# A change to a kernel

A Trainium2 kernel in raw Bass. Each change is traced through the code before it is run; then its result is given, and at the end why.

## The inputs

From the reference program:

~~~python
D_MODEL = 2048
BATCH = 1
SEQ = 256
DEPTH = 1
GRID_W = 64
CTX_LEN = 256
EPS = 1e-6
RWKV_HEADS = 16
RWKV_HEAD = 64
RWKV_DIM = RWKV_HEADS * RWKV_HEAD
DECAY_LORA = 96
AAA_LORA = 96
GATE_LORA = 256
N_DIR = 2
DECAY_SCALE = math.exp(-0.5)
LNX_EPS = 64e-5
MLA_HEADS = 16
Q_LORA = 512
KV_LORA = 512
QK_NOPE = 128
QK_ROPE = 64
V_HEAD = 128
ROPE_THETA = 10000.0
ATTN_SCALE = (QK_NOPE + QK_ROPE) ** -0.5
Q_BLOCK = 128
D_FF = 5632
CONV_W = 3
N_BRANCH = 2
RWKV_IN = 3 * RWKV_DIM + N_DIR * DECAY_LORA + N_DIR * AAA_LORA + GATE_LORA
MLA_IN = Q_LORA + KV_LORA + QK_ROPE
GATE_IN = N_BRANCH * D_MODEL
D_IN = RWKV_IN + MLA_IN + GATE_IN
RWKV_SPLITS = [RWKV_DIM, 2 * RWKV_DIM, 3 * RWKV_DIM,
               3 * RWKV_DIM + N_DIR * DECAY_LORA,
               3 * RWKV_DIM + N_DIR * (DECAY_LORA + AAA_LORA)]
DEPTH_2 = 2
D_POOL = D_MODEL // 2
D_ATTN = D_MODEL // 2
D_MIX = D_POOL + D_ATTN
POOL_WINDOWS = (2, 4, 8, 16)
N_POOL_GROUPS = len(POOL_WINDOWS)
O_POOL_V = 0
def setup_inputs(seed=0):
    out = dict(first_inputs(seed))
    for name, value in second_inputs(seed + 1).items():
        if name != "x":
            out[name + "_2"] = value
    return out
def setup_inputs(seed=0):
    import zlib
    import numpy as np
    out = dict(_drawn_inputs(seed))
    spreads = {}
    factors = {'norm_mix_pre': 4.66,
     'norm_mix_post': 8.0,
     'norm_ffn_pre': 6.715,
     'norm_ffn_post': 8.0,
     'rwkv_k_k': 46.211,
     'rwkv_k_a': 6.018,
     'rwkv_lnx_w': 38.494,
     'rwkv_lnx_b': 37.079,
     'mla_q_norm': 8.0,
     'mla_kv_norm': 8.0,
     'gate_b': 8.0,
     'ffn_conv_b': 8.0,
     'norm_w_2': 4.159,
     'pool_scale_2': 6.495,
     'q_norm_w_2': 8.0,
     'k_norm_w_2': 8.0,
     'lambda_q1_2': 3.711,
     'lambda_k1_2': 23.709,
     'lambda_k2_2': 7.969,
     'subln_w_2': 42.324}
    for name, (base, spread) in spreads.items():
        noise = np.random.default_rng([zlib.crc32(name.encode()), seed]).standard_normal(out[name].shape)
        drawn = base * np.exp(spread * noise) if base else spread * noise
        out[name] = __import__('jax').numpy.asarray(drawn.astype(out[name].dtype))
    for name, factor in factors.items():
        out[name] = (out[name] * factor).astype(out[name].dtype)
    return out
~~~

## The kernel

This version passes the check below. Parts that the changes do not touch are left out, as marked.

~~~python
from contextlib import ExitStack
import numpy as np
import concourse.bass as bass
from concourse import mybir
F32 = mybir.dt.float32
F32R = mybir.dt.float32r
ACT = mybir.ActivationFunctionType
ALU = mybir.AluOpType
AX = mybir.AxisListType
P = 128
D = 2048
DC = D // P
TOK = 256
T2 = 2 * TOK
N = 512
EPS = 1e-6
RW = 1024
LORA = 96
MLA0 = 3 * RW + 4 * LORA + 256
# ... lines 20 to 29 left out
HL = 4
LA = 3
# ... lines 32 to 38 stand in the diff
for _l in range(2):
    PHASES += [(f"poolv{_l}", 2, 16, 4, 3), (f"qkv{_l}", 2, 48, 12, 9), (f"poolg{_l}", 2, 16, 4, 3),
# ... lines 41 to 50 left out
C0, B0, D1 = _bases()
# ... lines 52 to 54 left out
RED_MID = RED_EARLY + 8 * RED_GATE + 4 * RED_WOUT
RED_ALL = RED_MID + 10 * RED_FFN
# ... lines 57 to 64 left out
VCOLS = _o
# ... lines 66 to 68 left out
COFF, _o = {}, 0
for _n, _w in CONST:
# ... lines 71 to 76 stand in the diff
    HOFF[_n] = _o
    _o += _w
# ... lines 79 to 81 left out
def constants():
# ... lines 83 to 98 left out
    put("eps", np.tile(np.array([[EPS, LNX_EPS]], np.float32), (P, 1)))
# ... lines 100 to 102 left out
    rot = np.zeros((P, P), np.float32)
# ... lines 104 to 118 left out
    first = [masks[0], masks[0].T]
# ... lines 120 to 129 left out
def head_constants():
    c = np.zeros((P, HCOLS), np.float32)
    half, row = np.arange(P) // 64, np.arange(P) % 32
    for i, n in enumerate("qk"):
        c[np.arange(P), HOFF["sum_" + n] + 2 * i + half] = 1
        c[:, HOFF["spread_" + n]:HOFF["spread_" + n] + P] = row[:, None] == 2 * i + half[None, :]
    c[:, HOFF["sum_o"]] = 1
    c[:, HOFF["spread_o"]:HOFF["spread_o"] + P] = (row == 0)[:, None]
    return c
def at(labels, label, it=0, base=0):
# ... lines 140 to 142 left out
        self.eng, self.sem, self.n, self.it, self.per, self.n0 = eng, sem, 0, 0, 0, 0
    def then(self, ins):
        ins.then_inc(self.sem, 1)
        self.n += 1
        self.eng.wait_ge(self.sem, self.it * self.per + self.n)
    def loop(self, it, per):
        self.it, self.per, self.n0 = it, per, self.n
# ... lines 150 to 152 left out
        self.it, self.per = 0, 0
def build(nc, A, out):
    ctx = ExitStack()
    with ctx:
        def sem(name):
            return ctx.enter_context(nc.semaphore(name))
        SBUF0 = 16512
        def sb(name, shape, kb, dt=F32):
            return nc.alloc_sbuf_tensor_at(name, shape, dt, offset=SBUF0 + int(kb * 1024))
        psum = ctx.enter_context(nc.psum_tensor("psum", [P, 8, 512], F32))
        PS = [psum[:, i, :] for i in range(8)]
        raw = sb("raw", [P, RAW, 2, N], 0)
        whi = sb("whi", [P, HL, N], 16, F32R)
        wlo = sb("wlo", [P, HL, N], 24, F32R)
# ... lines 167 to 173 stand in the diff
        vec = sb("vec", [P, VCOLS], 64.75)
        mod1 = sb("mod1", [P, 96, 2], 67)
        mod2 = sb("mod2", [P, 96, 2], 67.75)
        gain = sb("gain", [P, DC, 2], 68.5)
        cT = sb("cT", [P, 2, DC, 2], 68.75)
# ... lines 179 to 181 left out
        smx = sb("smx", [P, 16], 69.375)
# ... lines 183 to 193 stand in the diff
        cqlo = sb("cqlo", [P, 4, TOK], D0 + 84, F32R)
        kpe = sb("kpe", [P, T2], D0 + 88)
        oT = sb("oT", [P, 16, TOK], D0 + 90)
        ckv = sb("ckv", [P, 4, T2], D0 + 106)
        cq = sb("cq", [P, 4, TOK], D0 + 114)
        nsq1 = sb("nsq1", [P, 2, T2], D0 + 118)
        nrs1 = sb("nrs1", [P, T2], D0 + 122)
        nap1 = sb("nap1", [P, 3, T2], D0 + 124)
        ropet = sb("ropet", [P, 2, TOK], D0 + 135)
# ... lines 203 to 207 left out
        qpad = sb("qpad", [P, 2, TOK], D0 + 117)
# ... lines 209 to 277 left out
        x1 = sb("x1", [P, DC, TOK], D0 + 88)
# ... lines 279 to 281 left out
        ge = sb("ge", [P, 4, TOK], D0 + 4.25)
# ... lines 283 to 289 stand in the diff
        nrs6 = sb("nrs6", [P, T2], D0 + 74)
# ... lines 291 to 305 left out
        stmp = sb("stmp", [P, 2, T2], D0 + 96)
# ... lines 307 to 313 stand in the diff
        def H(name, rows=slice(0, P)):
            return hcon[rows, HOFF[name]:HOFF[name] + dict(HEAD_CONST)[name]]
        def V(name, i=0, n=1):
            return vec[:, VOFF[name] + i:VOFF[name] + i + n]
        def Vd(name, i, n=1):
            return vec[:, bass.ds(VOFF[name] + i, n)]
# ... lines 320 to 326 stand in the diff
        w_used = sem("w_used")
# ... lines 328 to 334 stand in the diff
        mod_ready = sem("mod_ready")
        sc_zero = sem("sc_zero")
        red_in = [sem(f"red_in{i}") for i in range(2)]
        red_done = sem("red_done")
        cond_in = sem("cond_in")
        cond_ready = sem("cond_ready")
# ... lines 341 to 348 stand in the diff
        n_f32 = sem("n_f32")
        n_hi = sem("n_hi")
        n_lo = sem("n_lo")
        dve_own = sem("dve_own")
        act_own = sem("act_own")
        mla_pe = sem("mla_pe")
# ... lines 355 to 361 stand in the diff
        MLA_ACT = ["exp0", "exp1", "exp2", "pT0", "exp3", "pT1", "pT2", "pT3"]
# ... lines 363 to 398 left out
        x1_in = sem("x1_in")
# ... lines 400 to 406 left out
        crow_in = sem("crow_in")
# ... lines 408 to 417 left out
        sg_done = sem("sg_done")
# ... lines 419 to 425 stand in the diff
        QK_HEADS = [0, 4, 1, 5, 2, 6, 3, 7]
# ... lines 427 to 447 left out
        nsq_of = [nsq0, nsq1, nsq1, nsq3, nsq3, nsq3, nsq6, nsq6]
        nrs_of = [nrs0, nrs1, nrs2, nrs3, nrs3, nrs3, nrs6, nrs6]
# ... lines 450 to 456 stand in the diff
        x2_keep = nc.dram_tensor("x2_keep", (P, DC, T2), F32, kind="Internal").ap()
        block = ctx.enter_context(nc.Block())
        @block.sync
        def _(sp):
            def seg(view, c0, lc0, nch):
                for r in range(nch // 2):
                    lc = lc0 + 2 * r
                    src = view(r)
                    c = c0 + lc
                    if not isinstance(c, int) or c >= 2 * RAW:
# ... lines 467 to 494 stand in the diff
                seg(cols(A["w_uq"], cq_, 384), C0["mla"] + it * 8, 4, 4)
            with sp.Fori(0, 4) as it:
                col = sp.snap(it * N + RW)
                seg(cols(w_in, col), C0["kv"] + it * 16, 0, 16)
            with sp.Fori(0, 2) as it:
                col = sp.snap(it * N)
# ... lines 501 to 503 left out
            with sp.Fori(0, 8) as it:
                col = sp.snap(it * N + GATE0)
                seg(cols(w_in, col), C0["gate"] + it * 16, 0, 16)
            for name, w in (("rproj", "w_rwkv_proj"), ("mproj", "w_mla_proj"), ("wout", "w_out")):
                n = 8 if name == "rproj" else 16
                with sp.Fori(0, 4) as it:
                    col = sp.snap(it * N)
# ... lines 511 to 517 left out
            with sp.Fori(0, 10) as it:
                c = C0["ffn"] + it * 48
                col, r0, r1 = sp.snap(it * N + N), sp.snap(it * N), sp.snap(it * N + 256)
# ... lines 521 to 524 left out
            for l in range(2):
                w = A["w_in_2"][l]
                def pairs(name, col0):
                    with sp.Fori(0, 2) as it:
                        col = sp.snap(it * N + col0)
                        seg(cols(w, col), C0[f"{name}{l}"] + it * 16, 0, 16)
                pairs("poolv", 0)
                with sp.Fori(0, 2) as it:
                    c = C0[f"qkv{l}"] + it * 48
                    cq_, ck, cv = sp.snap(it * N + 2048), sp.snap(it * N + 3072), sp.snap(it * N + 4096)
                    for i, col in enumerate((cq_, ck, cv)):
                        seg(cols(w, col), c, 16 * i, 16)
                pairs("poolg", 1024)
                pairs("attng", 5120)
# ... lines 539 to 553 stand in the diff
                        pool.wait_ge(red_done, 2 * m - 2)
                    pool.dma_start(red_raw[m % 2][:, :], A["w_adaT"][m // 2 * P:m // 2 * P + P, m % 2 * HALF:m % 2 * HALF + HALF]).then_inc(red_in[m % 2], 16)
            def ada_half(w, col, it, j, kh):
                c = 8 * j + kh
                if not isinstance(it, int) or it > 0 or c >= ADA_RAW:
                    pool.wait_ge(ada_used, 24 * it + c - ADA_RAW + 1 + 8 * ADA_HEAD)
# ... lines 560 to 566 stand in the diff
            pool.sem_inc(sh_free, 1)
# ... lines 568 to 650 left out
            pool.wait_ge(ada_used, 8 * (ADA_HEAD + 24))
# ... lines 652 to 654 left out
            pool.wait_ge(o_in, 16)
# ... lines 656 to 673 stand in the diff
                pool.dma_start(x2_keep, xall[:, :, :]).then_inc(x2_saved, 16)
                pool.wait_ge(x2_saved, 16 * l + 16)
                pool.wait_ge(n_lo, (3 + l) * DC + 8)
                pool.dma_start(pw[:, :, :, :], A["pool_w"][l].rearrange("g (k p) n -> p g k n", p=P)).then_inc(pw_in, 16)
                pool.wait_ge(pw_in, 16 * l + 16)
                pool.wait_ge(at_dve[l], 2 * len(AT_DVE[l]))
                pool.dma_start(xall[:, :, :], x2_keep).then_inc(x2_in, 16)
                pool.wait_ge(x2_in, 16 * l + 16)
        @block.tensor
        def _(pe):
            def ada_mm(kh, src):
                for kk in range(2):
                    for nh in range(2):
                        t = 32 * (2 * kk + nh)
                        mm = pe.matmul(PS[4][t:t + 32, 0:256], sc[:, 2 * kh + kk, :], src[:, kk, nh * 256:nh * 256 + 256],
                                       start=(kh == 0), stop=(kh == 7), tile_position=(0, t))
                mm.then_inc(ada_used, 1)
# ... lines 691 to 696 left out
            def ada_final(g, cond):
                pe.wait_ge(ada_out, g + 1)
                for m in range(4):
                    mm = pe.matmul(PS[4][:, 256 + 2 * m:258 + 2 * m], ada_sb[:, (m % 2) * P:(m % 2) * P + P],
                                   C("sel", 4 * cond + 2 * (m // 2), 4 * cond + 2 * (m // 2) + 2), start=True, stop=True)
                mm.then_inc(ada_fin, 1)
            def seg(c0, lc0, nch, b0, nblk, product, each=True, ready=None, between=None, parts=None):
                for k in range(nch):
                    slot = (lc0 + k) % HL
                    pe.wait_ge(w_lo, c0 + lc0 + k + 1)
                    if ready is not None:
                        pe.wait_ge(n_lo, ready + k + 1)
                    if parts and k % parts[1] == 0:
                        pe.wait_ge(s_lo, parts[0] + k // parts[1] + 1)
                    for m in range(nblk):
                        if k == 0 and callable(each):
                            each(m)
                        elif k == 0 and each:
                            pe.wait_ge(blk_free, b0 + m - 3)
                        pairs, dst, first = product(m, k, slot)
                        for i, (l, r) in enumerate(pairs):
                            mm = pe.matmul(dst, l, r, start=(k == 0 and i == 0 and first), stop=(k == nch - 1 and i == 2),
                                           skip_group_check=True)
                        if k == nch - 1 and m < nblk - 1:
                            mm.then_inc(blk_done, 1)
                    mm.then_inc(w_used, 1)
                    if between:
                        between(k)
            def rows(xhi, xlo, T, bank=0):
                def product(m, k, slot):
                    wh, wl = whi[:, slot, m * P:m * P + P], wlo[:, slot, m * P:m * P + P]
                    return [(wh, xhi(k)), (wh, xlo(k)), (wl, xhi(k))], PS[bank + m][:, 0:T], True
                return product
            h2 = rows(lambda k: hhi[:, :, k, :], lambda k: hlo[:, :, k, :], T2)
# ... lines 731 to 775 stand in the diff
                    return [(wh, ckvhi[:, k, :]), (wh, ckvlo[:, k, :]), (wl, ckvhi[:, k, :])], PS[m][:, :], True
                t = m - 2
                wh, wl = whi[:, slot, 256:512], wlo[:, slot, 256:512]
# ... lines 779 to 787 stand in the diff
                pe.matmul(PS[3][:, 0:TOK], rot, qraw[:, :], start=True, stop=True).then_inc(mla_pe, 1)
                def scores(u):
# ... lines 790 to 795 left out
                    pe.matmul(PS[u % 2][:, :], qpad[:, h, q0:q0 + P], kpe[:, :], start=False, stop=True).then_inc(mla_pe, 1)
                def turn(u):
# ... lines 798 to 800 left out
                    for kt in range(4):
                        tr = pe.transpose(PS[6][:, kt * P:kt * P + P], prob[:, u, kt * P:kt * P + P], ident)
# ... lines 803 to 1110 left out
            with pe.Fori(0, 10) as it:
                c, b = C0["ffn"] + it * 48, B0["ffn"] + it * 8
                seg(c, 0, 16, b, 4, f1, False, between=lambda k: k == 3 and pe.wait_ge(blk_free, b))
                down(c, 16, it, b)
                seg(c, 32, 16, b + 4, 4, f1_up, lambda m: pe.wait_ge(dn_free, it * 16 + 8 + m + 1),
# ... lines 1116 to 1128 stand in the diff
            for l in range(2):
                norm(DC, T2)
                hl = h2 if l == 0 else h1
                T = T2 if l == 0 else TOK
# ... lines 1133 to 1225 left out
                        seg(C0[f"{name}{l}"] + it * 16, 0, 16, B0[f"{name}{l}"] + it * 4, 4, hl)
# ... lines 1227 to 1239 stand in the diff
            def hi(c0, lcs, width=N):
                for lc in lcs:
                    c = c0 + lc
                    if lc % 2 == 0:
                        act.wait_ge(raw_in[(lc // 2) % RAW], 2 * c0 + 16 * (lc // 8 + 1))
                    if not isinstance(c, int) or c >= HL:
                        act.wait_ge(w_used, c - HL + 1)
                    act.activation(whi[:, lc % HL, 0:width], raw[:, (lc // 2) % RAW, lc % 2, 0:width], ACT.Copy).then_inc(w_hi, 1)
            def ada_take(g):
                act.wait_ge(ada_used, g * 8 + 8)
                act.activation(ada_sb[:, :], PS[4][:, 0:256], ACT.Copy).then_inc(ada_out, 1)
            def block_done(c_end, d0, m, nblk):
                if m < nblk - 1:
                    act.wait_ge(blk_done, d0 + m + 1)
# ... lines 1254 to 1310 stand in the diff
                d0 = D1["mla"] + it * 7
                hi(c, range(LA, 4))
                hi(c, range(4, 4 + LA), 384)
                act.wait_ge(n_lo, DC + 8)
                for m, dst in enumerate((k_sb[:, 0, :], k_sb[:, 1, :], v_sb[:, 0:2, :], v_sb[:, 2:4, :])):
                    if m == 3:
                        act.wait_ge(w_used, c + 4)
                    else:
                        act.wait_ge(blk_done, d0 + (1, 2, 4)[m])
                    act.activation(dst, PS[m][:, :], ACT.Copy).then_inc(blk_free, 1)
# ... lines 1321 to 1553 left out
            with act.Fori(0, 10) as it:
# ... lines 1555 to 1557 left out
                gelu(it + 1, c)
# ... lines 1559 to 1571 stand in the diff
                else:
                    norm(lambda k: xall[:, k, :], DC, T2, D, lambda k: act.wait_ge(blk_free, B0["out0"] + k + 1))
                split(DC, T2, nap6, lambda k: hhi[:, :, k, :], C0[f"poolv{l}"])
                T = T2 if l == 0 else TOK
# ... lines 1576 to 1660 left out
                act.wait_ge(w_used, C0[f"out{l}"])
                split_hi(mix[:, :, t0:T2], mixhi[:, :, t0:T2], lambda g: act.wait_ge(sg_done, 16 * l + 16), 2)
# ... lines 1663 to 1672 stand in the diff
            def lo(c0, lcs, width=N):
                for lc in lcs:
                    dve.wait_ge(w_hi, c0 + lc + 1)
                    dve.tensor_tensor(wlo[:, lc % HL, 0:width], raw[:, (lc // 2) % RAW, lc % 2, 0:width],
                                      whi[:, lc % HL, 0:width].bitcast(F32), ALU.subtract).then_inc(w_lo, 1)
            def reduced(n, cond, junk, acc=None):
                m, j = n // 2, n % 2
                dve.wait_ge(red_in[m % 2], 16 * (m // 2) + 16)
                if n >= 2:
                    dve.wait_ge(red_done, n - 1)
# ... lines 1683 to 1686 left out
            def ada_bias(g, mod, bias, n):
                dve.wait_ge(ada_fin, g + 1)
                dve.tensor_tensor(mod[:, bass.ds(n, 4), :], PS[4][:, 256:264].rearrange("p (m j) -> p m j", j=2),
                                  Vd(bias, n, 4).unsqueeze(2).to_broadcast([P, 4, 2]), ALU.add).then_inc(mod_ready, 1)
            nn, na = [0], [0]
            def norm_scale():
                rs = nrs_of[nn[0]]
                dve.wait_ge(n_std, nn[0] + 1)
                own.then(dve.reciprocal(rs[:, 0:nt_of[nn[0]]], rs[:, 0:nt_of[nn[0]]]))
                nn[0] += 1
                return rs
            def rest(T, buf, dst, upto_):
                while rest.n < upto_:
                    k = rest.n
                    dve.wait_ge(n_hi, k + 1)
                    d = rest.dst[k]
# ... lines 1703 to 1713 stand in the diff
                        dve.wait_ge(n_f32, i)
                    own.then(dve.tensor_tensor(buf[:, 0, 0:T], src(k), rs[:, 0:T], ALU.mult))
                    if T == T2:
                        own.then(dve.tensor_scalar(buf[:, 1 + i % 2, 0:TOK], buf[:, 0, 0:TOK], gain[:, k, 1:2], shift(k, 1), ALU.mult, ALU.add))
                        dve.tensor_scalar(buf[:, 1 + i % 2, TOK:T2], buf[:, 0, TOK:T2], gain[:, k, 0:1], shift(k, 0), ALU.mult, ALU.add).then_inc(n_f32, 1)
                    else:
                        dve.tensor_scalar(buf[:, 1 + i % 2, 0:T], buf[:, 0, 0:T], gain[:, k, 0:1], shift(k, 0), ALU.mult, ALU.add).then_inc(n_f32, 1)
                    rest.dst[i] = (lo_of(k), hi_of(k))
                    na[0] += 1
                    if after is not None and k >= 3:
# ... lines 1724 to 1730 stand in the diff
                    if i - rest.n >= 2:
                        rest(T, buf, None, i - 1)
                    if i >= 2:
                        dve.wait_ge(n_lo, i - 1)
                    dve.scalar_tensor_tensor(buf[:, 1 + i % 2, 0:T], src(k), g(k), rs[:, 0:T], ALU.mult, ALU.mult).then_inc(n_f32, 1)
# ... lines 1736 to 1739 left out
            dve.wait_ge(const_in, 48)
# ... lines 1741 to 1771 stand in the diff
                lo(c, range(LA, 4))
                lo(c, range(4, 4 + LA), 384)
                lo(c, range(4 + LA, 8), 384)
                lo(c, range(8, 8 + LA))
                dve.wait_ge(mla_pe, at(MLA_PE, "rot", it))
# ... lines 1777 to 1779 left out
                dve.tensor_tensor(qpad[64:P, 1, :], ropet[64:P, 0, :], ropet[64:P, 1, :], ALU.add).then_inc(mla_dve, 1)
# ... lines 1781 to 2168 left out
            for l in range(2):
# ... lines 2170 to 2173 left out
                T = T2 if l == 0 else TOK
# ... lines 2175 to 2296 left out
def layout(x):
# ... lines 2298 to 2302 left out
    vec = [fm(x["b_ada"][0]), fm(x["norm_mix_pre"][0]), fm(x["norm_mix_post"][0]), fm(x["norm_ffn_pre"][0]),
# ... lines 2304 to 2309 left out
    vec = np.ascontiguousarray(np.concatenate(vec, 1))
# ... lines 2311 to 2313 left out
    pvec = np.stack([fm(v).T for v in pair], 2)
    pvec = np.concatenate([pvec, np.zeros_like(pvec[:1])], 0)
    pvec2 = np.stack([fm(v).T for v in (x["rwkv_lnx_w"][0], x["rwkv_lnx_b"][0])], 2)
# ... lines 2317 to 2322 stand in the diff
    uq = x["mla_w_uq"][0].reshape(512, 8, 2, 192)
    uq = np.concatenate([uq[..., :128].reshape(512, 8, 256), uq[..., 128:].reshape(512, 8, 128)], 2).reshape(512, 8 * 384)
    ukv = x["mla_w_ukv"][0].reshape(512, 8, 2, 2, 128).transpose(0, 1, 3, 2, 4).reshape(512, 8 * 512)
# ... lines 2326 to 2332 stand in the diff
            "w_gate": x["ffn_w_gate"][0], "w_val": x["ffn_w_val"][0], "w_down": x["ffn_w_down"][0],
            "w_ada_2": np.ascontiguousarray(w_ada_2[:, :8 * N]), "w_adaT": np.ascontiguousarray(w_ada_2[:, 8 * N:].T), "cond": cond, "w_in_2": x["w_in_2"], "pool_w": x["pool_w_2"], "w_out_2": x["w_out_2"]}
def kernel(**inputs):
    import concourse.bacc as bacc
    from concourse.bass_utils import run_bass_kernel_spmd
# ... lines 2338 to 2344 stand in the diff
~~~

## The check

Each version is built for the chip and then run in the instruction-level simulator with its race detector on. The run must end, and the outputs must be finite and agree with the reference within bounds. A version can fail by a data race, a semaphore race, a deadlock, NaN or inf, wrong values, a read of memory that it has not written, or a refusal by the build. The simulator fills memory that was never written with NaN and refuses most reads of bytes that still belong to an earlier tile.

## Change 1, to the kernel above

~~~diff
--- before.py
+++ after.py
@@ -32,7 +32,7 @@
 ADA_RAW = 3
 ADA_HEAD = 8
 HALF = D // 2
-PHASES = [("ckv", 1, 16, 4, 3), ("cq", 1, 16, 4, 3), ("kpe", 1, 16, 1, 0), ("mla", 8, 8, 7, 7),
+PHASES = [("ckv", 1, 16, 4, 3), ("kpe", 1, 16, 1, 0), ("cq", 1, 16, 4, 3), ("mla", 8, 8, 7, 7),
           ("kv", 4, 16, 4, 3), ("r", 2, 16, 4, 3), ("lora", 1, 16, 4, 3), ("gl", 1, 16, 2, 1),
           ("rwkv", 8, 0, 0, 0), ("gate", 8, 16, 4, 3), ("rproj", 4, 8, 4, 3), ("mproj", 4, 16, 4, 3),
           ("wout", 4, 16, 4, 3), ("ffn0", 1, 32, 8, 6), ("ffn", 10, 48, 8, 18), ("ffn1", 1, 16, 0, 12)]
@@ -71,6 +71,7 @@
     COFF[_n] = _o
     _o += _w
 CCOLS = _o
+CFIRST = COFF["rot"]
 HEAD_CONST = [("sum_q", 32), ("sum_k", 32), ("sum_o", 32), ("spread_q", 128), ("spread_k", 128), ("spread_o", 128)]
 HOFF, _o = {}, 0
 for _n, _w in HEAD_CONST:
@@ -167,7 +168,7 @@
         ada_raw = [sb(f"ada_raw{i}", [P, 2, N], kb) for i, kb in enumerate((32, 36, 60.5))]
         red_raw = [sb(f"red_raw{i}", [P, HALF], 32 + 4 * i) for i in range(2)]
         red_sum = sb("red_sum", [P, 2, 2], 64.5)
-        ada_head = sb("ada_head", [P, 2, 8, 2, N], 70)
+        ada_head = sb("ada_head", [P, 8, 2, N], 70 + 64)
         ada_sb = sb("ada_sb", [P, 256], 40)
         sc = sb("sc", [P, DC, 32], 43)
         con = sb("con", [P, CCOLS], 45)
@@ -183,11 +184,10 @@
         D0 = 70
         hhi = sb("hhi", [P, 2, DC, TOK], D0 + 0, F32R)
         hlo = sb("hlo", [P, 2, DC, TOK], D0 + 32, F32R)
-        xrow = sb("xrow", [P, 4, D], D0 + 64)
         xT = sb("xT", [P, DC, T2], D0 + 96)
         nsq0 = sb("nsq0", [P, 2, T2], D0 + 128)
         nrs0 = sb("nrs0", [P, T2], D0 + 132)
-        nap0 = sb("nap0", [P, 3, T2], D0 + 64)
+        nap0 = sb("nap0", [P, 3, T2], 32)
         ckvhi = sb("ckvhi", [P, 4, T2], D0 + 64, F32R)
         ckvlo = sb("ckvlo", [P, 4, T2], D0 + 72, F32R)
         cqhi = sb("cqhi", [P, 4, TOK], D0 + 80, F32R)
@@ -283,7 +283,6 @@
         uhi = sb("uhi", [P, 4, TOK], D0 + 32, F32R)
         ulo = sb("ulo", [P, 4, TOK], D0 + 36, F32R)
         yffn = sb("yffn", [P, DC, TOK], D0 + 64)
-        crow = sb("crow", [P, 2, D], D0 + 0)
         xall = sb("xall", [P, DC, T2], D0 + 104)
         nap6 = sb("nap6", [P, 3, T2], D0 + 64)
         nsq6 = sb("nsq6", [P, 2, T2], D0 + 84)
@@ -307,7 +306,6 @@
         pw = sb("pw", [P, 4, 2, 256], D0 + 120)
         xp = sb("xp", [P, 2, 2, TOK + 32], D0 + 128)
         sw = sb("sw", [P, 2, 2, TOK + 32], D0 + 132.5)
-        orow = sb("orow", [P, 2, D], D0 + 0)
         def C(name, a=0, b=None):
             w = dict(CONST)[name]
             return con[:, COFF[name] + a:COFF[name] + (w if b is None else b)]
@@ -320,7 +318,7 @@
         ident, ones, bones, bmean, rot = C("ident"), C("ones"), C("bones"), C("bmean"), C("rot")
         cos, sin = C("cos"), C("sin")
         const_in = sem("const_in")
-        rows_in = sem("rows_in")
+        xT_in = [sem(f"xT_in{i}") for i in range(4)]
         raw_in = [sem(f"raw_in{i}") for i in range(RAW)]
         w_hi = sem("w_hi")
         w_lo = sem("w_lo")
@@ -328,7 +326,7 @@
         blk_done = sem("blk_done")
         blk_free = sem("blk_free")
         ada_in = [sem(f"ada_in{i}") for i in range(ADA_RAW)]
-        ada_hin = [sem(f"ada_hin{i}") for i in range(2)]
+        ada_hin = [sem(f"ada_hin{i}") for i in range(8)]
         ada_used = sem("ada_used")
         ada_out = sem("ada_out")
         ada_fin = sem("ada_fin")
@@ -341,8 +339,6 @@
         cond_st = sem("cond_st")
         cond_in2 = sem("cond_in2")
         sc_ready = sem("sc_ready")
-        tr_done = sem("tr_done")
-        tr_out = sem("tr_out")
         n_sq = sem("n_sq")
         n_mm = sem("n_mm")
         n_std = sem("n_std")
@@ -355,7 +351,6 @@
         mla_act = sem("mla_act")
         mla_dve = sem("mla_dve")
         rope_mm = sem("rope_mm")
-        x_saved = sem("x_saved")
         w_in = A["w_in"]
         MLA_PE = ["rot", "S0", "S1", "S2", "S3", "T0", "T1", "PV0", "T2", "T3", "PV1"]
         MLA_DVE = ["q", "nmx0", "nmx1", "pn0", "nmx2", "pn1", "nmx3", "pn2", "pn3", "o0", "o1"]
@@ -419,7 +414,7 @@
         at_pe = [sem(f"at_pe{l}") for l in range(2)]
         at_act = [sem(f"at_act{l}") for l in range(2)]
         at_dve = [sem(f"at_dve{l}") for l in range(2)]
-        fin_tr, fin_cp, out_st = sem("fin_tr"), sem("fin_cp"), sem("out_st")
+        out_st = sem("out_st")
         TILES = [[0, 1, 2, 3], [2, 3]]
         UNITS = [[(h, t) for h in range(4) for t in TILES[l]] for l in range(2)]
         last_of = lambda l, u: UNITS[l][u][1] == 3
@@ -450,7 +445,6 @@
         nt_of = [T2, T2, TOK, TOK, TOK, TOK, T2, T2]
         def like(buf, dst):
             return buf.rearrange("p (s t) -> p s t", t=TOK) if len(dst.shape) == 3 else buf
-        x_keep = nc.dram_tensor("x_keep", (P, DC, TOK), F32, kind="Internal").ap()
         rkv = nc.dram_tensor("rkv", (24, P, T2), F32, kind="Internal").ap()
         o_keep = nc.dram_tensor("o_keep", (P, 16, TOK), F32, kind="Internal").ap()
         cond_keep = nc.dram_tensor("cond_keep", (P, 2, D), F32, kind="Internal").ap()
@@ -467,28 +461,26 @@
                         sp.wait_ge(w_lo, c - 2 * RAW + 2)
                     slot = (lc // 2) % RAW
                     sp.dma_start(raw[:, slot, :, 0:src.shape[2]], src).then_inc(raw_in[slot], 16)
-            def cols(w, col, n=N):
-                return lambda r: w[256 * r:256 * r + 256, bass.ds(col, n)].rearrange("(a p) n -> p a n", p=P)
-            sp.dma_start(con[:, :], A["consts"]).then_inc(const_in, 16)
+            def cols(w, col, n=N, r0=0):
+                return lambda r: w[256 * (r + r0):256 * (r + r0) + 256, bass.ds(col, n)].rearrange("(a p) n -> p a n", p=P)
+            sp.dma_start(cT[:, :, :, :], A["cT"]).then_inc(const_in, 16)
             sp.dma_start(vec[:, :], A["vec"]).then_inc(const_in, 16)
-            sp.dma_start(cT[:, :, :, :], A["cT"]).then_inc(const_in, 16)
-            for t in range(2):
-                sp.dma_start(xrow[:, t, :], A["ctx"][P * t:P * t + P, :]).then_inc(rows_in, 16)
-                sp.dma_start(xrow[:, 2 + t, :], A["x"][P * t:P * t + P, :]).then_inc(rows_in, 16)
-            def ada_group(p, col, it=None):
+            sp.dma_start(con[:, 0:CFIRST], A["consts"][:, 0:CFIRST]).then_inc(const_in, 16)
+            def ada_group(g):
+                col = (g + 4) % ADA_HEAD * N
                 for kh in range(8):
-                    if it is not None:
-                        sp.wait_ge(ada_used, it * 16 + 8 * p - 15 + kh)
-                    sp.dma_start(ada_head[:, p, kh, :, :], A["w_ada"][256 * kh:256 * kh + 256, bass.ds(col, N)].rearrange("(a p) n -> p a n", p=P)).then_inc(ada_hin[p], 16)
-            for p in range(2):
-                ada_group(p, p * N)
-            with sp.Fori(1, ADA_HEAD // 2) as it:
-                c0, c1 = sp.snap(it * 2 * N), sp.snap(it * 2 * N + N)
-                ada_group(0, c0, it)
-                ada_group(1, c1, it)
-            seg(cols(w_in, MLA0 + 512), C0["ckv"], 0, 16)
+                    n = 8 * g + kh
+                    if n >= 8:
+                        sp.wait_ge(ada_used, n - 7)
+                    sp.dma_start(ada_head[:, kh, :, :], A["w_ada"][256 * kh:256 * kh + 256, col:col + N].rearrange("(a p) n -> p a n", p=P)).then_inc(ada_hin[kh], 16)
+            for g in range(5):
+                ada_group(g)
+            for r0, r1, g in ((0, 4, 5), (4, 6, 6), (6, 8, 7)):
+                seg(cols(w_in, MLA0 + 512, N, r0), C0["ckv"], 2 * r0, 2 * (r1 - r0))
+                ada_group(g)
+            sp.dma_start(con[:, CFIRST:CCOLS], A["consts"][:, CFIRST:CCOLS]).then_inc(const_in, 16)
+            seg(cols(A["w_kpe"], 0, P), C0["kpe"], 0, 16)
             seg(cols(w_in, MLA0), C0["cq"], 0, 16)
-            seg(cols(A["w_kpe"], 0, P), C0["kpe"], 0, 16)
             with sp.Fori(0, 8) as it:
                 cu, cq_ = sp.snap(it * N), sp.snap(it * 384)
                 seg(cols(A["w_ukv"], cu), C0["mla"] + it * 8, 0, 4)
@@ -539,15 +531,14 @@
                 with sp.Fori(0, 4) as it:
                     col = sp.snap(it * N)
                     seg(cols(A["w_out_2"][l], col), C0[f"out{l}"] + it * 16, 0, 16)
-            for t in range(2):
-                sp.wait_ge(fin_cp, 32)
-                sp.dma_start(out[P * t:P * t + P, :], orow[:, t, :]).then_inc(out_st, 16)
-            sp.wait_ge(out_st, 32)
+            for k0, k1 in ((0, 4), (4, 8), (8, 12), (12, 13), (13, 14), (14, 15), (15, 16)):
+                sp.wait_ge(blk_free, B0["out1"] + k1)
+                sp.dma_start(out[:, k0:k1, :], xall[:, k0:k1, TOK:T2]).then_inc(out_st, 16)
+            sp.wait_ge(out_st, 7 * 16)
         @block.gpsimd
         def _(pool):
-            pool.wait_ge(tr_out, DC)
-            pool.dma_start(x_keep, xT[:, :, TOK:T2]).then_inc(x_saved, 16)
-            pool.wait_ge(x_saved, 16)
+            for i in range(4):
+                pool.dma_start(xT[:, 4 * i:4 * i + 4, :], A["xT"][:, 4 * i:4 * i + 4, :]).then_inc(xT_in[i], 16)
             def reduce_in(n0, n1):
                 for m in range(n0 // 2, n1 // 2):
                     if m >= 2:
@@ -560,7 +551,6 @@
                 if not isinstance(it, int):
                     pool.sem_inc(pool_gate, 1)
                 pool.dma_start(ada_raw[c % ADA_RAW][:, :, :], A[w][256 * kh:256 * kh + 256, bass.ds(col, N)].rearrange("(a p) n -> p a n", p=P)).then_inc(ada_in[c % ADA_RAW], 16)
-            pool.wait_ge(ada_fin, ADA_HEAD)
             pool.wait_ge(mla_dve, 8 * len(MLA_DVE))
             pool.dma_start(o_keep, oT[:, :, :]).then_inc(o_saved, 16)
             pool.dma_start(cond_e[:, :, :], A["cond"]).then_inc(cond_in, 16)
@@ -656,18 +646,17 @@
             reduce_in(RED_EARLY + 4, RED_EARLY + 8 * RED_GATE + 4)
             pool.wait_ge(cond_in2, 16)
             pool.wait_ge(s_lo, 2 + 4)
-            pool.dma_start(x1[:, :, :], x_keep).then_inc(x1_in, 16)
+            pool.dma_start(x1[:, :, :], A["xT"][:, :, TOK:T2]).then_inc(x1_in, 16)
             pool.wait_ge(x1_in, 16)
             reduce_in(RED_EARLY + 8 * RED_GATE + 4, RED_ALL)
             pool.wait_ge(u_lo, 44)
-            for t in range(2):
-                pool.dma_start(crow[:, t, :], A["ctx_2"][P * t:P * t + P, :]).then_inc(crow_in, 16)
+            pool.wait_ge(red_done, RED_ALL)
+            pool.dma_start(xall[:, :, 0:TOK], A["ctx_2T"]).then_inc(crow_in, 16)
             pool.dma_start(hcon[:, :], A["hconsts"]).then_inc(hcon_in, 16)
             pool.wait_ge(hcon_in, 16)
-            pool.wait_ge(crow_in, 32)
+            pool.wait_ge(crow_in, 16)
             for l in range(2):
                 if l == 0:
-                    pool.wait_ge(tr_out, 2 * DC)
                     pool.wait_ge(x1_done, 2 * DC)
                 else:
                     pool.wait_ge(blk_free, B0["poolv1"])
@@ -731,45 +720,51 @@
             h1 = rows(lambda k: hhi[:, 1, k, :], lambda k: hlo[:, 1, k, :], TOK)
             nq = [0]
             nn = [0]
+            def norm_step(k, n, T):
+                pe.wait_ge(n_sq, nq[0] + 1)
+                if k == 0 and nn[0] > 0:
+                    pe.wait_ge(n_std, nn[0])
+                pe.matmul(PS[5][:, 0:T], ones, nsq_of[nn[0]][:, nq[0] % 2, 0:T], start=(k == 0),
+                          stop=(k == n - 1)).then_inc(n_mm, 1)
+                nq[0] += 1
+                nn[0] += k == n - 1
             def norm(n, T):
                 for k in range(n):
-                    pe.wait_ge(n_sq, nq[0] + 1)
-                    if k == 0 and nn[0] > 0:
-                        pe.wait_ge(n_std, nn[0])
-                    pe.matmul(PS[5][:, 0:T], ones, nsq_of[nn[0]][:, nq[0] % 2, 0:T], start=(k == 0),
-                              stop=(k == n - 1)).then_inc(n_mm, 1)
-                    nq[0] += 1
-                nn[0] += 1
+                    norm_step(k, n, T)
+            def head_group(g):
+                if g:
+                    pe.wait_ge(mod_ready, g)
+                for kh in range(8):
+                    pe.wait_ge(ada_hin[kh], 16 * g + 16)
+                    ada_mm(kh, ada_head[:, kh, :, :])
+            def head_final(g):
+                ada_final(g, 0)
             pe.wait_ge(const_in, 48)
-            pe.wait_ge(rows_in, 64)
-            for d in range(DC):
-                if d >= 2:
-                    pe.wait_ge(tr_out, d - 1)
-                for t in range(4):
-                    tr = pe.transpose(PS[6 + d % 2][:, t * P:t * P + P], xrow[:, t, d * P:d * P + P], ident)
-                tr.then_inc(tr_done, 1)
+            pe.wait_ge(sc_ready, 2)
+            head_group(0)
             norm(DC, T2)
-            pe.wait_ge(sc_ready, 2)
-            with pe.Fori(0, ADA_HEAD // 2) as it:
-                for p in range(2):
-                    g = it * 2 + p
-                    pe.wait_ge(ada_hin[p], it * 128 + 128)
-                    if p == 1:
-                        pe.wait_ge(mod_ready, g)
-                    for kh in range(8):
-                        ada_mm(kh, ada_head[:, p, kh, :, :])
-                    ada_final(g, 0)
-                pe.wait_ge(mod_ready, it * 2 + 2)
-            seg(C0["ckv"], 0, 16, 0, 4, h2, each=False, ready=0)
-            pe.wait_ge(blk_free, B0["cq"])
-            seg(C0["cq"], 0, 16, 0, 4, h1, each=False)
+            head_final(0)
+            for g in range(1, 5):
+                head_group(g)
+                head_final(g)
+            def shifts(k):
+                if k % 4 == 0 and k < 12:
+                    head_group(5 + k // 4)
+                if k % 4 == 1 and k < 12:
+                    head_final(5 + k // 4)
+            def key_steps(k):
+                if k == 2:
+                    pe.wait_ge(const_in, 64)
+                    pe.wait_ge(blk_free, B0["kpe"] + 1)
+                    pe.matmul(PS[6][:, 0:TOK], rot, kpe[:, TOK:T2], start=True, stop=True).then_inc(rope_mm, 1)
+                if 3 <= k < 7:
+                    norm_step(k - 3, 4, T2)
+            seg(C0["ckv"], 0, 16, 0, 4, h2, each=False, ready=0, between=shifts)
+            pe.wait_ge(mod_ready, ADA_HEAD)
+            seg(C0["kpe"], 0, 16, 0, 1, rows(lambda k: hhi[:, :, k, :], lambda k: hlo[:, :, k, :], T2, 4), each=False)
             pe.wait_ge(blk_free, B0["kpe"])
-            seg(C0["kpe"], 0, 16, 0, 1, h2, each=False)
-            norm(4, T2)
-            norm(4, TOK)
-            pe.wait_ge(blk_free, B0["mla"])
-            pe.matmul(PS[6][:, 0:TOK], rot, kpe[:, TOK:T2], start=True, stop=True).then_inc(rope_mm, 1)
-            pe.wait_ge(n_lo, DC + 8)
+            seg(C0["cq"], 0, 16, 0, 4, h1, each=False, between=key_steps)
+            pe.wait_ge(n_lo, DC + 4)
             def ukv(m, k, slot):
                 if m < 2:
                     wh, wl = whi[:, slot, m * P:m * P + P], wlo[:, slot, m * P:m * P + P]
@@ -779,9 +774,11 @@
                 xh, xl = ckvhi[:, k, t * P:t * P + P], ckvlo[:, k, t * P:t * P + P]
                 return [(xh, wh), (xh, wl), (xl, wh)], PS[2 + t // 2][:, (t % 2) * 256:(t % 2) * 256 + 256], t % 2 == 0
             uq = rows(lambda k: cqhi[:, k, :], lambda k: cqlo[:, k, :], TOK)
-            with pe.Fori(0, 8) as it:
+            for it in range(8):
                 pe.wait_ge(blk_free, B0["mla"] + it * 7)
-                seg(C0["mla"] + it * 8, 0, 4, 0, 6, ukv, each=False)
+                seg(C0["mla"] + it * 8, 0, 4, 0, 6, ukv, each=False, between=lambda k: it == 0 and k == 0 and norm(4, TOK))
+                if it == 0:
+                    pe.wait_ge(n_lo, DC + 8)
                 pe.wait_ge(blk_free, B0["mla"] + it * 7 + 4)
                 seg(C0["mla"] + it * 8, 4, 4, 0, 3, uq, each=False)
                 pe.wait_ge(blk_free, B0["mla"] + it * 7 + 7)
@@ -1116,13 +1113,6 @@
                     between=lambda k: k == 3 and pe.wait_ge(dn_free, it * 16 + 16))
             down(C0["ffn1"], 0, 10)
             pe.wait_ge(dn_free, 160 + 12)
-            pe.wait_ge(crow_in, 32)
-            for d in range(DC):
-                if d >= 2:
-                    pe.wait_ge(tr_out, DC + d - 1)
-                for t in range(2):
-                    tr = pe.transpose(PS[6 + d % 2][:, t * P:t * P + P], crow[:, t, d * P:d * P + P], ident)
-                tr.then_inc(tr_done, 1)
             norm(DC, TOK)
             pe.wait_ge(lam_pr, 1)
             pe.matmul(PS[7][:, 256:260], ones, lam[:, 0:4], start=True, stop=True).then_inc(lam_mm, 1)
@@ -1227,13 +1217,6 @@
                 xm = rows(lambda k: mixhi[:, k, t0:T2], lambda k: mixlo[:, k, t0:T2], T)
                 with pe.Fori(0, 4) as it:
                     seg(C0[f"out{l}"] + it * 16, 0, 16, B0[f"out{l}"] + it * 4, 4, xm, parts=(10 + 8 * l, 2))
-            pe.wait_ge(blk_free, B0["out1"] + 16)
-            for d in range(DC):
-                for t in range(2):
-                    i = 2 * d + t
-                    if i >= 2:
-                        pe.wait_ge(fin_cp, i - 1)
-                    pe.transpose(PS[6 + t][:, 0:P], xall[:, d, TOK + t * P:TOK + t * P + P], ident).then_inc(fin_tr, 1)
         @block.scalar
         def _(act):
             own = Own(act, act_own)
@@ -1254,57 +1237,62 @@
                 else:
                     act.wait_ge(w_used, c_end)
             nq, nn, na = [0], [0], [0]
+            def square(src, T, ready=None):
+                if ready:
+                    ready()
+                if nq[0] >= 2:
+                    act.wait_ge(n_mm, nq[0] - 1)
+                act.activation(nsq_of[nn[0]][:, nq[0] % 2, 0:T], src, ACT.Square).then_inc(n_sq, 1)
+                nq[0] += 1
+            def root(T, width):
+                act.wait_ge(n_mm, nq[0])
+                act.activation(nrs_of[nn[0]][:, 0:T], PS[5][:, 0:T], ACT.Sqrt, bias=C("eps", 0, 1), scale=1.0 / width).then_inc(n_std, 1)
+                nn[0] += 1
             def norm(src, n, T, width, ready=None):
-                sq, rs = nsq_of[nn[0]], nrs_of[nn[0]]
                 for k in range(n):
-                    if ready:
-                        ready(k)
-                    if nq[0] >= 2:
-                        act.wait_ge(n_mm, nq[0] - 1)
-                    act.activation(sq[:, nq[0] % 2, 0:T], src(k), ACT.Square).then_inc(n_sq, 1)
-                    nq[0] += 1
-                act.wait_ge(n_mm, nq[0])
-                act.activation(rs[:, 0:T], PS[5][:, 0:T], ACT.Sqrt, bias=C("eps", 0, 1), scale=1.0 / width).then_inc(n_std, 1)
-                nn[0] += 1
-            def split(n, T, buf, dst, after=None):
+                    square(src(k), T, ready and (lambda: ready(k)))
+                root(T, width)
+            def split(n, T, buf, dst, after=None, width=N, then=None):
                 for k in range(n):
                     act.wait_ge(n_f32, na[0] + 1)
                     act.activation(dst(k), like(buf[:, 1 + na[0] % 2, 0:T], dst(k)), ACT.Copy).then_inc(n_hi, 1)
                     na[0] += 1
                     if after is not None and k >= 2:
-                        hi(after, [LA + k - 2])
+                        hi(after, [LA + k - 2], width if LA + k - 2 >= 16 else N)
+                    if then:
+                        then(k)
             act.wait_ge(const_in, 48)
             act.wait_ge(sc_zero, 1)
             for j in range(2):
                 act.activation(sc[:, :, 2 * j:2 * j + 2], cT[:, j, :, :], ACT.Silu).then_inc(sc_ready, 1)
-            for d in range(DC):
-                act.wait_ge(tr_done, d + 1)
-                act.activation(xT[:, d, :], PS[6 + d % 2][:, :], ACT.Copy).then_inc(tr_out, 1)
-            norm(lambda k: xT[:, k, :], DC, T2, D, lambda k: act.wait_ge(tr_out, k + 1))
-            with act.Fori(0, ADA_HEAD) as it:
-                ada_take(it)
+            norm(lambda k: xT[:, k, :], DC, T2, D, lambda k: act.wait_ge(xT_in[k // 4], 16))
+            for g in range(5):
+                ada_take(g)
             hi(0, range(LA))
             c = C0["ckv"]
-            split(DC, T2, nap0, lambda k: hhi[:, :, k, :], c)
-            hi(c, range(LA + 14, 16 + LA))
-            act.wait_ge(x_saved, 16)
+            split(DC, T2, nap0, lambda k: hhi[:, :, k, :], c, P, lambda k: k % 4 == 2 and k < 12 and ada_take(5 + k // 4))
+            hi(c, range(LA + 14, 16 + LA), P)
             for m in range(4):
                 block_done(c + 16, D1["ckv"], m, 4)
                 act.activation(ckv[:, m, :], PS[m][:, :], ACT.Copy).then_inc(blk_free, 1)
+            c = C0["kpe"]
+            hi(c, range(LA, 16), P)
+            hi(c, range(16, 16 + LA))
+            act.wait_ge(w_used, c + 16)
+            act.activation(kpe[:, :], PS[4][:, :], ACT.Copy).then_inc(blk_free, 1)
             c = C0["cq"]
-            hi(c, range(LA, 16))
-            hi(c, range(16, 16 + LA), P)
+            for i in range(LA, 16):
+                hi(c, (i,))
+                if 3 <= i < 7:
+                    square(ckv[:, i - 3, :], T2, lambda: act.wait_ge(blk_free, B0["ckv"] + i - 2))
+                if i == 10:
+                    root(T2, 512)
+            hi(c, range(16, 16 + LA))
+            split(4, T2, nap1, lambda k: ckvhi[:, k, :])
             for m in range(4):
                 block_done(c + 16, D1["cq"], m, 4)
                 act.activation(cq[:, m, :], PS[m][:, 0:TOK], ACT.Copy).then_inc(blk_free, 1)
-            c = C0["kpe"]
-            hi(c, range(LA, 16), P)
-            hi(c, range(16, 16 + LA))
-            norm(lambda k: ckv[:, k, :], 4, T2, 512, lambda k: act.wait_ge(blk_free, B0["ckv"] + k + 1))
-            act.wait_ge(w_used, c + 16)
-            act.activation(kpe[:, :], PS[0][:, :], ACT.Copy).then_inc(blk_free, 1)
             norm(lambda k: cq[:, k, :], 4, TOK, 512, lambda k: act.wait_ge(blk_free, B0["cq"] + k + 1))
-            split(4, T2, nap1, lambda k: ckvhi[:, k, :])
             split(4, TOK, nap1, lambda k: cqhi[:, k, :])
             with act.Fori(0, 8) as it:
                 c = C0["mla"] + it * 8
@@ -1559,13 +1547,10 @@
                 hi(c, range(28 + LA, 48 + LA))
                 u_split(B0["ffn"] + it * 8 + 4)
             hi(C0["ffn1"], range(LA, 16 + LA))
-            for d in range(DC):
-                act.wait_ge(tr_done, DC + d + 1)
-                act.activation(xall[:, d, 0:TOK], PS[6 + d % 2][:, 0:TOK], ACT.Copy).then_inc(tr_out, 1)
             norm(lambda k: yffn[:, k, :], DC, TOK, D, lambda k: act.wait_ge(dn_free, 160 + k + 1))
             act.wait_ge(lam_mm, 1)
             act.activation(lam[:, 0:4], PS[7][:, 256:260], ACT.Exp).then_inc(lam_e, 1)
-            act.wait_ge(tr_out, 2 * DC)
+            act.wait_ge(crow_in, 16)
             for l in range(2):
                 if l == 0:
                     norm(lambda k: xall[:, k, :], DC, T2, D, lambda k: act.wait_ge(x1_done, DC + k + 1))
@@ -1663,10 +1648,6 @@
                 with act.Fori(0, 4 if l == 0 else 3) as it:
                     hi(C0[f"out{l}"] + it * 16, range(LA, 16 + LA))
             hi(C0["out1"] + 48, range(LA, 16))
-            for d in range(DC):
-                for t in range(2):
-                    act.wait_ge(fin_tr, 2 * d + t + 1)
-                    act.activation(orow[:, t, d * P:d * P + P], PS[6 + t][:, 0:P], ACT.Copy).then_inc(fin_cp, 1)
         @block.vector
         def _(dve):
             own = Own(dve, dve_own)
@@ -1703,11 +1684,13 @@
                     dve.tensor_tensor(d[0], like(buf[:, 1 + k % 2, 0:T], d[0]), d[1].bitcast(F32), ALU.subtract).then_inc(n_lo, 1)
                     rest.n += 1
             rest.n, rest.dst = 0, {}
-            def modulated(n, T, src, buf, rs, shift, hi_of, lo_of, after=None):
+            def modulated(n, T, src, buf, rs, shift, hi_of, lo_of, after=None, width=N, first=None):
                 for k in range(n):
                     i = na[0]
                     if i - rest.n >= 2:
                         rest(T, buf, None, i - 1)
+                    if first:
+                        first(k)
                     if i >= 2:
                         dve.wait_ge(n_lo, i - 1)
                     if i >= 1:
@@ -1724,7 +1707,7 @@
                         lo(after, [LA + k - 3])
                 rest(T, buf, None, na[0])
                 if after is not None:
-                    lo(after, [LA + n - 3])
+                    lo(after, [LA + n - 3], width if LA + n - 3 >= 16 else N)
             def gained(n, T, src, buf, rs, g, hi_of, lo_of):
                 for k in range(n):
                     i = na[0]
@@ -1741,31 +1724,39 @@
             dve.tensor_scalar(mu_keep[:, :], V("mu", 0, 30), -1.0, 1.0, ALU.mult, ALU.add)
             dve.tensor_scalar(mu_half[:, :], V("mu", 0, 30), 0.5, None, ALU.mult)
             rs = norm_scale()
-            with dve.Fori(0, ADA_HEAD) as it:
-                ada_bias(it, mod1, "b_ada", it * 4)
-            dve.wait_ge(mod_ready, ADA_HEAD)
+            for g in range(4):
+                ada_bias(g, mod1, "b_ada", 16 + 4 * g)
+            dve.wait_ge(mod_ready, 4)
             own.then(dve.scalar_tensor_tensor(gain[:, :, :], mod1[:, 16:32, :], 1.0, V("mix_pre", 0, 16).unsqueeze(2).to_broadcast([P, 16, 2]),
                                               ALU.add, ALU.mult))
             c = C0["ckv"]
-            lo(0, range(LA))
+            def shift_in(k):
+                if k % 4 == 0:
+                    ada_bias(4 + k // 4, mod1, "b_ada", k)
+                    dve.wait_ge(mod_ready, 5 + k // 4)
+                if k == 0:
+                    lo(c, range(LA))
             modulated(DC, T2, lambda k: xT[:, k, :], nap0, rs, lambda k, j: mod1[:, k, j:j + 1],
-                      lambda k: hhi[:, :, k, :], lambda k: hlo[:, :, k, :], c)
-            lo(c, range(LA + 14, 16 + LA))
-            c = C0["cq"]
-            lo(c, range(LA, 16))
-            lo(c, range(16, 16 + LA), P)
+                      lambda k: hhi[:, :, k, :], lambda k: hlo[:, :, k, :], c, P, shift_in)
+            lo(c, range(LA + 14, 16 + LA), P)
             c = C0["kpe"]
             lo(c, range(LA, 16), P)
             lo(c, range(16, 16 + LA))
-            rs = norm_scale()
+            own.then(dve.memset(qpad[:, :, :], 0.0))
+            c = C0["cq"]
+            for i in range(LA, 16):
+                lo(c, (i,))
+                if i == 6:
+                    dve.wait_ge(rope_mm, 1)
+                    dve.tensor_tensor(ropet[:, 0, :], kpe[:, TOK:T2], cos, ALU.mult)
+                    own.then(dve.tensor_tensor(ropet[:, 1, :], PS[6][:, 0:TOK], sin, ALU.mult))
+                    own.then(dve.tensor_tensor(kpe[:, TOK:T2], ropet[:, 0, :], ropet[:, 1, :], ALU.add))
+                if i == 11:
+                    rs = norm_scale()
             gained(4, T2, lambda k: ckv[:, k, :], nap1, rs, lambda k: V("kv_norm", k), lambda k: ckvhi[:, k, :], lambda k: ckvlo[:, k, :])
+            lo(c, range(16, 16 + LA))
             rs = norm_scale()
             gained(4, TOK, lambda k: cq[:, k, :], nap1, rs, lambda k: V("q_norm", k), lambda k: cqhi[:, k, :], lambda k: cqlo[:, k, :])
-            dve.wait_ge(rope_mm, 1)
-            dve.tensor_tensor(ropet[:, 0, :], kpe[:, TOK:T2], cos, ALU.mult)
-            own.then(dve.tensor_tensor(ropet[:, 1, :], PS[6][:, 0:TOK], sin, ALU.mult))
-            own.then(dve.tensor_tensor(kpe[:, TOK:T2], ropet[:, 0, :], ropet[:, 1, :], ALU.add))
-            own.then(dve.memset(qpad[:, :, :], 0.0))
             with dve.Fori(0, 8) as it:
                 own.loop(it, 9)
                 c = C0["mla"] + it * 8
@@ -2317,6 +2308,8 @@
     pvec2 = np.concatenate([np.zeros_like(pvec2[:1]), pvec2], 0)
     def two(a, b):
         return np.stack([a.reshape(DC, P).T, b.reshape(DC, P).T], 2)
+    def feature_major(a):
+        return np.ascontiguousarray(a.T.reshape(DC, P, -1).transpose(1, 0, 2))
     cT = np.ascontiguousarray(np.stack([two(x["c"], x["c_ctx"]), two(x["c_2"], x["c_ctx_2"])], 1))
     cond = np.tile(np.stack([x["c_2"].reshape(D), x["c_ctx_2"].reshape(D)])[None], (P, 1, 1))
     w_ada_2 = np.concatenate(list(x["w_ada_2"]), 1)
@@ -2326,7 +2319,7 @@
     w_in = x["w_in"][0]
     kpe = w_in[:, MLA0 + 1024:MLA0 + 1088]
     lora = lambda w: np.concatenate([w[0].transpose(1, 0, 2), np.zeros((LORA, 2, P), np.float32)], 2)
-    return {"consts": constants(), "hconsts": head_constants(), "vec": vec, "pvec": pvec, "pvec2": pvec2, "cT": cT, "x": x["x"][0], "ctx": x["ctx"][0], "ctx_2": x["ctx_2"][0],
+    return {"consts": constants(), "hconsts": head_constants(), "vec": vec, "pvec": pvec, "pvec2": pvec2, "cT": cT, "xT": feature_major(np.concatenate([x["ctx"][0], x["x"][0]], 0)), "ctx_2T": feature_major(x["ctx_2"][0]),
             "w_ada": x["w_ada"][0], "w_in": w_in, "w_kpe": np.ascontiguousarray(np.concatenate([kpe, kpe], 1)),
             "w_uq": np.ascontiguousarray(uq), "w_ukv": np.ascontiguousarray(ukv), "w2": lora(x["rwkv_w2"]), "a2": lora(x["rwkv_a2"]),
             "g2": x["rwkv_g2"][0], "w_rwkv_proj": x["w_rwkv_proj"][0], "w_mla_proj": x["w_mla_proj"][0], "w_out": x["w_out"][0],
@@ -2338,7 +2331,7 @@
     arrays = layout({k: np.asarray(v) for k, v in inputs.items()})
     nc = bacc.Bacc("TRN2", target_bir_lowering=False, num_devices=1)
     A = {k: nc.dram_tensor(f"in_{k}", a.shape, F32, kind="ExternalInput").ap() for k, a in arrays.items()}
-    out = nc.dram_tensor("out", (TOK, D), F32, kind="ExternalOutput").ap()
+    out = nc.dram_tensor("out", (P, DC, TOK), F32, kind="ExternalOutput").ap()
     build(nc, A, out)
     r = run_bass_kernel_spmd(nc, [{f"in_{k}": a for k, a in arrays.items()}], core_ids=[0])
-    return r.results[0]["out"].reshape(1, TOK, D)
+    return np.ascontiguousarray(r.results[0]["out"].reshape(P, DC, TOK).transpose(2, 1, 0)).reshape(1, TOK, D)
~~~

### Trace

1. Hunks in order.
 - PHASES: `kpe` before `cq`.
 - `CFIRST` splits the constants.
 - `ada_head` becomes 8 slots at 134 KiB; `nap0` moves to 32 KiB; `xrow`, `crow`, `orow` go.
 - Semaphores: `xT_in[4]`, `ada_hin[8]` in; `rows_in`, `tr_*`, `x_saved`, `fin_*` out.
 - Sync queue: constants split, `ada_group(g)` per slot, ckv weights interleaved with groups 5 to 7, output stored feature-major from `xall`.
 - Gpsimd: `xT` loaded directly, x1 from `A["xT"]`, `ctx_2T` into `xall`.
 - Tensor: `norm_step`, head groups inside ckv; kpe in PS[4]; rope matmul and ckv norm inside cq; mla unrolled; transposes gone.
 - Scalar: squares of ckv inside the cq loop, ckv split before the cq copies.
 - Vector: shifts inside `modulated`, qpad memset before the cq `lo` loop, rope inside that loop.
 - Host: `feature_major` and the output transpose.

2. Layout sums (KiB). `ada_head` is 8·2·512·4 B = 32, so 134..166, and `xT` is 166..198. `nap0` is 6, so 32..38, over `ada_raw0/1` and `red_raw`; `ada_sb` at 40 is clear. Does a gpsimd load reach 32..40 while `nap0` lives? The printed `pool.wait_ge(mla_dve, 8 * len(MLA_DVE))` still stands before `o_keep`, and it needs the whole mla loop, after the first norm. That closes it.

3. ada slots. Group g, slot kh: n = 8g+kh and the load waits `ada_used >= n-7`. For n=8 this is 1, the matmul that read slot 0. For n=63 it is 56, the last matmul of group 6. The tensor queue waits `ada_hin[kh] >= 16g+16`; one load per slot is in flight, so a full count means landed data. Closed.

4. Could the interleaved groups deadlock? Group 5 runs after ckv chunk 0, which needs `n_lo` 1 and `w_lo` 1. Vector gives the first three weights in `shift_in(0)`, and `rest` raises `n_lo` during k=2 and 3. Scalar takes group 5 after split k=2. Vector waits for its bias at k=4, while `head_final(5)` follows chunk 1 and needs `n_lo` 2, already given by `rest` at k=3. Group 6: chunk 4 needs `w_lo` 5, from `lo(after,[4])` at k=4, and `n_lo` 5, from `rest` at k=6; the bias is waited for at k=8. Group 7 follows likewise, at k=12. The sync queue gives chunks 0..7 before group 5's waits, 8..11 before group 6's. No cycle appears.

5. PS[4]. A head group waits `mod_ready >= g`, so the preceding bias read has ended. kpe starts after `mod_ready >= 8`. Scalar's copy of PS[4] waits `w_used` at the end of kpe. No two engines meet in that bank. PS[6] is written by the rope matmul after kpe is free and const_in is 64, and read after `rope_mm`. Closed.

6. Moved memset. The buffers under `D0 = 70`: `cq` at D0+114, 4 KiB, 184..188; `qpad` at D0+117, 2·256·4 B = 2 KiB, 187..189; `nsq1` at D0+118, 4 KiB, 188..192. Thus `qpad[:,0,:]` is exactly `cq[:,3,:]`, and `qpad[:,1,:]` is the first 1 KiB of `nsq1[:,0,:]`. Before the change the memset came after both `gained` calls, when cq and nsq1 were dead. Does the new place still follow them? It precedes every `lo` of cq 3..15, so it precedes both uses.

7. Order of memset against the first ckv square. Scalar, cq loop, i=3: `hi(c,(3,))`, then `square(ckv[:, 0, :], ...)`. The first norm used 16 squares, so nq=16 and the slot is 16%2=0: the write covers 188..190, including `qpad[:,1,:]`. Its waits are `blk_free >= B0["ckv"]+1`, satisfied by scalar's own copy, and `n_mm >= 15`, satisfied by the first norm. The preceding `hi` waits `w_used >= C0["cq"]+3-4+1 = C0["cq"]`, the end of kpe; the raw load waits on earlier weights only.

8. Could the end of kpe imply the memset? The tensor queue's last kpe chunk needs `w_lo >= C0["kpe"]+16`, which vector gives in `lo(c, range(LA, 16), P)`. Next come the three `lo` for cq chunks 0..2, then the memset. Nothing in w_used reaching C0["cq"] requires those later instructions. Could the raw wait for chunk 3 imply it? Chunk 3 lies in the pair 2,3, whose DMA is held by `w_lo >= c-2·RAW+2`; `raw` spans 16 KiB, so RAW is 4, and that is C0["cq"]+2-8+2 = C0["cq"]-4, again before the memset. The reverse direction: vector's three `lo` wait `w_hi` for cq chunks 0..2, issued by scalar before i=3, so the memset does not wait for the square either. `own.then` waits only on `dve_own`. Two writes by ScalarE and VectorE to 188..189 have no ordering.

9. Does the tensor read hide this? `norm_step(0)` comes after cq chunk 3, with `w_lo >= C0["cq"]+4`, which vector gives after the memset. So the read follows both writes, but their mutual order stays free; if the memset lands second, half of the square becomes zero.

10. A second consequence: after the memset scalar copies PS[3] into `cq[:,3,:]`, over `qpad[:,0,:]`, and later squares dirty `qpad[:,1,:]`. The printed loop write fills `qpad[64:P, 1, :]`; the memset supplied zeros for the other half, and scores multiply all 128 rows of qpad by the doubled kpe. Whether an unprinted loop line clears the halves is not visible; one memset before the loop did that job in the earlier version. The rope score would then read stale bytes of `cq` and `nsq1` on every schedule: on a chip finite and wrong, and in the check a read of bytes that still belong to an earlier tile.

11. Remaining places. The output DMA waits `blk_free` per chunk of xall, and host transposition matches (P, DC, TOK). `ctx_2T` waits `u_lo` and `red_done`; layer 0's norm waits `crow_in`. The unrolled mla runs `norm(4, TOK)` at chunk 0 into PS[5], and `n_lo >= DC+8` precedes uq. No further fault appears.

12. Forecast: the unordered VectorE memset and ScalarE square on 188..189 KiB come early and need no particular timing for a race detector to report. The destroyed zeros of qpad would show later, in the scores' reads of an earlier tile's bytes, so the race ranks first.

Verdict before the run: it fails with a data race (chance of passing: 5 in 100).

### Result

The version failed with a data race.

~~~text
RaceCondition: Single-core race (core 0)
WRITE(nsq1_85) without proper synchronization with prior op WRITE(qpad_94) which is DVE instruction #113, but this WRITE is only synchronized with DVE instructions through #109.
Prior Instruction I-19355 : DVE Memset out=[dt.float32@qpad_94_set:[[512, 128], [1, 512]]] mode=Const constant=0  update:S[dve_own]++1
Current Instruction I-14821 : ACT Activation wait:S[n_mm]>=15 out=[dt.float32@nsq1_85_set:[[1024, 128], [1, 512]]] in=[dt.float32@ckv_83_set:[[2048, 128], [1, 512]], 0, 1, 0] func=ActivationFunctionType.Square  update:S[n_sq]++1
~~~

## Trying a fix

Steps 6 to 8 found it: the message pairs DVE memset #113 of `qpad` with the ACT square into `nsq1` after `n_mm>=15`, ordered only through DVE #109. One repair is to put the memset after both uses of the shared bytes. The old place also restores the zeros of step 10.

~~~diff
--- before.py
+++ after.py
@@ -1743,5 +1743,4 @@
             lo(c, range(LA, 16), P)
             lo(c, range(16, 16 + LA))
-            own.then(dve.memset(qpad[:, :, :], 0.0))
             c = C0["cq"]
             for i in range(LA, 16):
@@ -1758,4 +1757,5 @@
             rs = norm_scale()
             gained(4, TOK, lambda k: cq[:, k, :], nap1, rs, lambda k: V("q_norm", k), lambda k: cqhi[:, k, :], lambda k: cqlo[:, k, :])
+            own.then(dve.memset(qpad[:, :, :], 0.0))
             with dve.Fori(0, 8) as it:
                 own.loop(it, 9)
~~~

The second `norm_scale()` waits for the root, which follows all squares of cq and the matmuls that read `nsq1`. VectorE itself consumes `cq[:, 3, :]`, and ScalarE's `n_hi` likely confirms that read before the memset. The total of `own` before the mla loop is unchanged, and no space is added. The risk is a second fault that the early race hid, above all in the `ctx_2T` load over left-out buffers; the printed orders look sound. Chance of passing: 77 in 100.

The patched version passed the check.

The run confirms that no race remains that the check finds; the patched version was not run on a chip. The patch cures the fault and gives up only the memset's early place. "The second `norm_scale()`" is the third of vector's calls: the first serves `xT`. The wait on `n_hi` at the end of `gained` rests on left-out lines, as "likely" says. The pass does not prove each hunk alone.

## Why change 1 failed

The deciding rule, that engines run independently and are ordered only by semaphores, is from the Trainium skill's architecture page. Before the change the memset followed both norms of `ckv` and `cq`, whose `n_std` waits covered the squares and their reads. A chip can be harmed too: a memset landing second zeroes the squares of 256 tokens before `norm_step` reads them.

The trace in hindsight. The forecast before the run was right. Steps 7 and 8 decided it: the overlap at 188..189 KiB, the wait on `C0["cq"]`, and the three `lo` between that value and the memset.

Step 6 is false in "so it precedes both uses". The memset does precede the copy into `cq[:,3,:]`, which needs all cq chunks, but it is unordered with the first `nsq1` square, as step 8 then shows.

Step 10 named a second fault, zeros in `qpad` overwritten before the mla loop. The overwriting follows from printed lines. That wrong scores result rests on left-out loop lines and was not run. The patched version lacks it, because its memset follows the last use of `cq` and `nsq1` before that loop. Its pass is also consistent with steps 2 to 5 and 11, which found no fault, for the check only.

To carry over. When a clear of a buffer or another engine's work is moved, list every buffer whose bytes overlap the cleared one. For each read or write of those bytes by another engine, find the wait that orders it with the clear. Either that access waits for a count that covers the clear itself, and not merely an instruction a few places before it, or the clear waits for that access, as in the patch. Then see that nothing overwrites the zeros between the clear and the reads that need them.
